# A change to a kernel

A Trainium2 kernel in Tile. Each change is traced through the code before it is run; then its result is given, and at the end why.

## The inputs

From the reference program:

~~~python
D_MODEL = 1024
BATCH = 1
SEQ = 256
DEPTH = 2
D_FF = 2816
N_EVEN = (DEPTH + 1) // 2
N_ODD = DEPTH // 2
N_ADA = 9
EPS = 1e-6
NEG_INF = -1e30
Q_BLOCK = 128
CONV_WIDTH = 512
CONV_GROUPS = 8
CONV_TAPS = 3
MLA_HEADS = 8
MLA_NOPE = 64
MLA_ROPE = 32
MLA_V = 64
Q_LORA = 256
KV_LORA = 128
ROPE_THETA = 10000.0
HY_IN = 3 * CONV_WIDTH + Q_LORA + KV_LORA + MLA_ROPE
HY_MIX = CONV_WIDTH + MLA_HEADS * MLA_V
NSA_HEADS = 16
NSA_KV_HEADS = 2
NSA_GROUP = NSA_HEADS // NSA_KV_HEADS
NSA_DK = 64
CMP_BLOCK = 32
CMP_STRIDE = 16
CMP_HID = 128
SLC_BLOCK = 64
N_SEL = 8
WINDOW = 512
FORCE_SCORE = 1e4
NSA_KV_W = 2 * NSA_KV_HEADS * NSA_DK
NSA_IN = NSA_HEADS * NSA_DK + 3 * NSA_KV_W + 3 * NSA_HEADS
HEAD_DIM = 64
MEM_DIM = D_MODEL // 4
MEM_HEADS = MEM_DIM // HEAD_DIM
MEM_LEN = 256
FOX_DIM = D_MODEL - MEM_DIM
FOX_HEADS = FOX_DIM // HEAD_DIM
CONV_DIM = D_MODEL - MEM_DIM
CONV_WIDTH_2 = 31
D_FF_2 = ((8 * D_MODEL // 3 + 127) // 128) * 128
N_EXPERTS = 8
TOP_K = 2
DEPTH_3 = 1
def setup_inputs(seed=0):
    out = dict(first_inputs(seed))
    for name, value in second_inputs(seed + 1).items():
        if name != "x":
            out[name + "_2"] = value
    for name, value in third_inputs(seed + 2).items():
        if name != "x":
            out[name + "_3"] = value
    return out
def setup_inputs(seed=0):
    import zlib
    import numpy as np
    out = dict(_drawn_inputs(seed))
    spreads = {}
    factors = {'hy_q_norm': 7.921,
     'hy_kv_norm': 8.0,
     'nsa_cmp_pe': 3.291,
     'nsa_gate_b': 6.179,
     'norm_mix_2': 4.004,
     'norm_mem_2': 8.0,
     'g_mq_2': 8.0,
     'g_mk_2': 8.0,
     'fox_g_q_2': 5.473,
     'fox_g_k_2': 4.301,
     'conv_b_in_2': 5.188,
     'conv_ln_g_2': 2.843,
     'conv_ln_b_2': 3.45,
     'q_norm_g_3': 5.06,
     'k_norm_g_3': 4.608,
     'norm_xattn_g_3': 6.756,
     'norm_mem_g_3': 4.302,
     'xq_norm_g_3': 7.039,
     'xk_norm_g_3': 6.845,
     'conv_b_3': 36.603,
     'norm_ffn_g_3': 3.67}
    for name, (base, spread) in spreads.items():
        noise = np.random.default_rng([zlib.crc32(name.encode()), seed]).standard_normal(out[name].shape)
        drawn = base * np.exp(spread * noise) if base else spread * noise
        out[name] = __import__('jax').numpy.asarray(drawn.astype(out[name].dtype))
    for name, factor in factors.items():
        out[name] = (out[name] * factor).astype(out[name].dtype)
    return out
~~~

## The kernel

This version passes the check below. Parts that the changes do not touch are left out, as marked.

~~~python
import math
from contextlib import ExitStack
import numpy as np
import concourse.bass as bass
import concourse.tile as tile
from concourse import mybir
from concourse.bass import ds
from concourse.masks import make_identity
F32 = mybir.dt.float32
F32R = mybir.dt.float32r
BF = mybir.dt.bfloat16
I32 = mybir.dt.int32
AF = mybir.ActivationFunctionType
OP = mybir.AluOpType
AX = mybir.AxisListType
PSUM = bass.MemoryType.PSUM
P = 128
D = 1024
KD = D // P
S = 256
FF = 2816
EPS = 1e-6
# ... lines 23 to 26 left out
class Packed:
    def __init__(self, nc, shapes):
# ... lines 29 to 32 left out
        for key, (shape, dtype) in shapes.items():
            n = int(np.prod(shape))
            self.aps[key] = nc.dram_tensor(f"w_{key}", (n,), mybir.dt.from_np(np.dtype(dtype)),
# ... lines 36 to 49 left out
        for key, (shape, dtype) in self.shapes.items():
# ... lines 51 to 64 left out
    first, cols = [], []
# ... lines 66 to 82 left out
        cols.append((n, 8, lambda a, n=n: chunked(a[n + "_3"][0])))
# ... lines 84 to 133 left out
class Norm:
    def __init__(self, bd, x, a, b, dst, inplace=False):
        self.bd, self.x, self.a, self.b, self.dst = bd, x, a, b, dst
        self.ss = [None, None]
        self.xn = list(x) if inplace else [None, None]
        self.inplace = inplace
    def ready(self):
        if callable(self.a):
            self.a, self.b = self.a()
    def stats(self, t, n):
# ... lines 144 to 148 left out
        sl = slice(n * 512, (n + 1) * 512)
# ... lines 150 to 155 left out
        nc.vector.tensor_scalar(v, v, EPS, None, op0=OP.add)
        return bd.rsqrt(bd.small(1, tag="r"), v, 1)
    def scale(self, t, act=False):
        bd, nc = self.bd, self.bd.nc
        r = self.factor(t)
        for n in range(2):
            sl = slice(n * 512, (n + 1) * 512)
# ... lines 163 to 166 left out
    def turn(self, t, halves=(0, 1)):
        bd, nc = self.bd, self.bd.nc
        a, b = self.a, self.b
        sl = slice(t * P, (t + 1) * P)
        hs = []
        for i in halves:
# ... lines 173 to 176 left out
            hv = bd.tmp().rearrange("p (c q) -> p c q", q=P)
# ... lines 178 to 180 left out
            else:
                for c in range(4):
# ... lines 183 to 186 left out
                    else:
                        nc.scalar.activation(hv[:, c], p[:, c * P:(c + 1) * P], AF.Identity, scale=a[:, k:k + 1],
                                             bias=b[:, k:k + 1])
            hs.append((c0, hv))
        for c0, hv in hs:
            bd.store_split((self.dst[0][:, c0:c0 + 4, sl], self.dst[1][:, c0:c0 + 4, sl]), hv)
    def all(self, t, act=False):
        for n in range(2):
            self.stats(t, n)
        self.scale(t, act)
class Twice(Norm):
    def ready(self):
        super().ready()
        self.g = self.bd.final_gains()
    def stats(self, t, n):
# ... lines 202 to 205 left out
        sl = slice(n * 512, (n + 1) * 512)
        x, y, ss = self.x[t][:, sl], self.xn[t][:, sl], self.ss[t]
        nc.vector.tensor_tensor(y, x, self.g[:, sl], op=OP.mult)
        nc.scalar.activation(bd.tmp(), x, AF.Square, accum_out=ss[:, n:n + 1])
        nc.scalar.activation(bd.tmp(), y, AF.Square, accum_out=ss[:, 2 + n:3 + n])
    def scale(self, t, act=False):
        bd, nc = self.bd, self.bd.nc
        v, ss = bd.small(2, tag="lnv"), self.ss[t]
# ... lines 214 to 218 left out
        for i, dst in enumerate((self.x[t], self.xn[t])):
            for n in range(2):
                sl = slice(n * 512, (n + 1) * 512)
                nc.vector.tensor_scalar(dst[:, sl], self.xn[t][:, sl], r[:, i:i + 1], None, op0=OP.mult)
class Router(Norm):
# ... lines 224 to 227 left out
    def scale(self, t, act=False):
        nc, g = self.bd.nc, self.g
        r = self.factor(t)
        for n in range(2):
            sl = slice(n * 512, (n + 1) * 512)
            nc.vector.scalar_tensor_tensor(self.xn[t][:, sl], self.x[t][:, sl], r, g[:, sl], op0=OP.mult, op1=OP.mult)
    def turn(self, t):
        bd, nc = self.bd, self.bd.nc
        zt = []
        for c in range(0, KD, 4):
            p = bd.transposes(self.xn[t][:, c * P:], 4)
            z = bd.tmp().rearrange("p (c q) -> p c q", q=P)
            (nc.scalar.copy if c else nc.vector.tensor_copy)(z, p)
            zt += [z[:, k] for k in range(4)]
        lp = bd.ps()
        for k, z in enumerate(zt):
            bd.mm(lp[:, :8], z, self.wr[:, k], k == 0, k == KD - 1)
# ... lines 245 to 254 left out
class Build:
    RAW, PART, SPLIT = 6, 1024, 4
    ON_DVE = (31, 31, 31, 4, 0, 0)
    def __init__(self, tc, pk, consts, out, stop=None, start=None, plan=None):
        self.tc, self.nc, self.pk, self.consts, self.result = tc, tc.nc, pk, consts, out
        self.stop, self.start = stop, start
        self.nid = 0
        self.plan, self.record = plan, []
        self.asked = self.loaded = self.cut = self.freed = 0
# ... lines 264 to 270 stand in the diff
        self.cp = ctx.enter_context(tc.tile_pool(name="cp", bufs=1))
        self.wp = ctx.enter_context(tc.tile_pool(name="wp", bufs=self.SPLIT))
        self.tp = ctx.enter_context(tc.tile_pool(name="tp", bufs=4))
        self.sp = ctx.enter_context(tc.tile_pool(name="sp", bufs=2))
        self.hp = ctx.enter_context(tc.tile_pool(name="hp", bufs=1))
        self.pp = ctx.enter_context(tc.tile_pool(name="pp", bufs=8, space=PSUM))
    def name(self, s):
        self.nid += 1
        return f"{s}_{self.nid}"
    def const(self, shape, dt, n):
        return self.cp.tile(shape, dt, tag=n, name=n)
    def tmp(self, cols=512, dt=F32, tag="tmp", bufs=None):
        kw = {} if bufs is None else {"bufs": bufs}
        return self.tp.tile([P, cols], dt, tag=tag, name=self.name(tag), **kw)
    def small(self, cols=32, dt=F32, tag="sm", bufs=2):
        return self.sp.tile([P, cols], dt, tag=tag + str(cols), name=self.name(tag), bufs=bufs)
    def ps(self):
        return self.pp.tile([P, 512], F32, tag="ps", name=self.name("ps"))
    def tile(self, pool, shape, tag, bufs=1, dt=F32):
        return pool.tile(shape, dt, tag=tag, name=self.name(tag), bufs=bufs)
    def setup(self):
        nc = self.nc
        self.x = self.const([P, 2, D], F32, "x")
# ... lines 294 to 303 left out
    def load_x(self):
        for t in range(2):
            self.nc.sync.dma_start(self.x[:, t], self.pk.flat("x", t * P * D, [[D, P], [1, D]]))
    def load(self, n, pool):
        a = self.consts[n]
        t = pool.tile(list(a.shape), F32, tag="tmp" if pool is self.tp else n, name=self.name(n))
        self.nc.gpsimd.dma_start(t, a)
        return t
    def load_row(self, key, off, n, pool, rows=P):
# ... lines 313 to 315 left out
    def load_cols(self, i, pool):
        width = sum(w for _, w, _ in COLS[i])
# ... lines 318 to 320 left out
        for n, w, _ in COLS[i]:
            self.off[n] = (o, w)
            o += w
    def col(self, n, i=None, w=1):
        o, width = self.off[n]
        return self.pcol[:, o:o + width] if i is None else self.pcol[:, o + i:o + i + w]
    def defer(self, f, wait=0):
        self.pending.append((f, wait))
    def run_pending(self, last=False):
        fs, self.pending = self.pending, []
        for f, wait in fs:
            if wait and not last:
                self.pending.append((f, wait - 1))
            else:
                f()
    def feed(self, n=1):
        for _ in range(min(n, len(self.fill))):
# ... lines 338 to 340 left out
            self.feed()
    def background(self, n=1):
        for _ in range(min(n, len(self.bg))):
            self.bg.pop(0)()
    def parts(self, n):
        return [(o, min(o + self.PART, n)) for o in range(0, n, self.PART)]
    def fetch(self, item, c0, c1):
        key, gather, n, _ = item
        t = self.wp.tile([P, self.PART], F32, tag="raw", name=self.name("raw"), bufs=self.RAW)
# ... lines 350 to 356 stand in the diff
            lim = self.freed + self.SPLIT - (0 if want is not None else spare)
            raw = self.raws.get(self.cut)
            if cut and raw and len(raw) == len(self.parts(self.plan[self.cut][2])) and self.cut < lim and \
                    (want is None or self.cut <= want):
# ... lines 361 to 367 stand in the diff
                if len(raw) == len(ps):
                    self.loaded += 1
            else:
                return
    def wtile(self, key, idx, k0, k1, cols):
        w = sum(c1 - c0 for c0, c1 in cols)
        n = (k1 - k0) * w
        assert n <= 2048
        if self.late:
            self.free(0, spare=0)
        i = self.asked
        self.asked += 1
        if self.plan is None:
            item = (key, wpiece(idx, k0, k1, cols), n, w)
            self.record.append(item)
            return self.split([self.fetch(item, *c) for c in self.parts(n)], n, w)
        assert self.plan[i][0] == key and self.plan[i][2:] == (n, w)
        self.pump(i)
        assert self.cut > i, (key, self.cut, i, self.freed)
        return self.ready.pop(i)
    def free(self, n=1, quiet=False, spare=1):
        n, self.late = n + self.late, 0
        self.freed += n
        self.pump(spare=spare)
        self.owed += n * self.rate
        if not quiet:
            n = min(int(self.owed), n + 1)
            self.owed -= n
            self.background(n)
    def split(self, parts, n, w, pool=None):
        nc = self.nc
        pool = pool or self.wp
        h = pool.tile([P, 2048], F32R, tag="wh", name=self.name("wh"))
        l = pool.tile([P, 2048], F32R, tag="wl", name=self.name("wl"))
        o = 0
        for t in parts:
            c = slice(o, o + t.shape[1])
# ... lines 405 to 410 stand in the diff
    def token_gemm(self, ps, xs, w, first, last):
        wh, wl = w
        for k, (a, b) in enumerate(xs):
            self.mm(ps, a, wh[:, k], first and k == 0, False)
            self.mm(ps, a, wl[:, k], False, False)
            self.mm(ps, b, wh[:, k], False, last and k == len(xs) - 1)
    def chunks(self, xs, k0=0, k1=None):
        k1 = xs[0].shape[1] if k1 is None else k1
        return [(xs[0][:, k], xs[1][:, k]) for k in range(k0, k1)]
    def of(self, xs, t, k0, k1):
        return [tuple(v[:, t * P:(t + 1) * P] for v in c) for c in xs[k0:k1]]
    def gemm(self, xs, groups, skew=False, half=None):
        kc = len(xs)
        outs, tiles = [], []
        for key, idx, cols in groups:
            w = sum(c1 - c0 for c0, c1 in cols)
            step = min(kc, 2048 // w)
            ps = [self.ps()[:, :w] for _ in range(2)]
            outs.append(ps)
            for k0 in range(0, kc, step):
                tiles.append((ps, key, idx, k0, min(kc, k0 + step), cols))
        if skew:
            ws = [self.wtile(key, idx, k0, k1, cols) for _, key, idx, k0, k1, cols in tiles]
        for t in range(2 if skew else 1):
            for i, (ps, key, idx, k0, k1, cols) in enumerate(tiles):
                if skew and i == len(tiles) - 1:
                    self.run_pending()
                w = ws[i] if skew else self.wtile(key, idx, k0, k1, cols)
                for u in ([t] if skew else range(2)):
                    self.token_gemm(ps[u], self.of(xs, u, k0, k1), w, k0 == 0, k1 == kc)
# ... lines 441 to 443 left out
                elif not skew or t == 1:
# ... lines 445 to 452 left out
        tiles = [(k0, k0 + 4, self.wtile(key, idx, k0, k0 + 4, cols)) for k0 in range(0, kc, 4)]
# ... lines 454 to 465 left out
    def out_steps(self, xs, key, idx, norm=None, gate=None, held=3):
        kc = len(xs)
        tiles = [(k, min(k + 2, kc)) for k in range(0, kc, 2)]
        held = min(held, len(tiles))
# ... lines 470 to 472 left out
        if gate is not None:
            gate = gate()
# ... lines 475 to 485 left out
        for i, (k0, k1) in enumerate(tiles[:-held]):
# ... lines 487 to 493 left out
            if i == 2 and gate is not None:
                row, gate = gate(), None
        ws = []
        for n in range(2):
# ... lines 498 to 503 left out
            if n == 0:
                self.run_pending()
                self.pump(spare=0)
                if gate is not None:
                    row, gate = gate(), None
# ... lines 509 to 527 left out
        for _ in self.out_steps(*args):
            pass
    def rsqrt(self, out, v, n):
# ... lines 531 to 535 left out
        a = self.small(32, F32, "rqa")[:, :n]
        if n == 1:
            h = self.small(n, F32, "rqh")
# ... lines 539 to 550 left out
    def rstd(self, x, n, junk):
        nc = self.nc
        ss = self.small(1, tag="ss")
        nc.scalar.activation(junk, x, AF.Square, accum_out=ss)
        v = self.small(1, tag="v")
        nc.vector.tensor_scalar(v, ss, 1.0 / n, EPS, op0=OP.mult, op1=OP.add)
        return self.rsqrt(self.small(1, tag="r"), v, 1)
    def store_split(self, hl, src):
        h, l = hl
        self.nc.scalar.copy(h, src)
        self.nc.vector.tensor_tensor(l, src, h.bitcast(F32), op=OP.subtract)
    def pair(self, pool, shape, tag, bufs=1):
        return tuple(pool.tile(shape, F32R, tag=tag + x, name=self.name(tag + x), bufs=bufs) for x in "hl")
    def norm(self, a, b=None):
        self.hT = self.pair(self.hp, [P, KD, S], "hT")
        return Norm(self, [self.x[:, t] for t in range(2)], a, b, self.hT)
    def ada_setup(self):
        nc = self.nc
        self.cact = self.tile(self.fp, [P, D], "cact")
# ... lines 570 to 586 stand in the diff
            self.aux_next += 1
    def ada(self, l, m):
        nc = self.nc
        while len(self.aux) < 2 and self.aux_next < self.aux_last:
            self.ada_load()
        t = self.aux.pop(0)
        c = self.mod[l][:, m:m + 1]
# ... lines 594 to 600 stand in the diff
        while self.ada_done < 72 * l + 8 * j + 8:
            self.background()
        return self.mod[l][:, 8 * j:8 * j + 8]
    def ada_norm(self, l, i):
        def gains():
            sh, sc = self.need(l, 3 * i), self.need(l, 3 * i + 1)
            a = self.small(8, tag="mg")
            self.nc.vector.scalar_tensor_tensor(a, sc, 1.0, self.col(f"norm_g{l}{i}"), op0=OP.add, op1=OP.mult)
            return a, sh
        return self.norm(gains)
    def ada_gate(self, l, i, factor):
        nc = self.nc
        g = self.need(l, 3 * i + 2)
        r = self.tile(self.fp, [P, D], "row")
        rv = r.rearrange("p (c q) -> p c q", q=P)
        for n in range(2):
            c = slice(4 * n, 4 * n + 4)
            nc.vector.tensor_tensor(rv[:, c], self.ident[:, None, :].to_broadcast([P, 4, P]),
                                    g[:, c, None].to_broadcast([P, 4, P]), op=OP.mult)
        def spread():
            for n in range(2):
                p = self.ps()
                sl = slice(n * 512, (n + 1) * 512)
                self.mm(p, self.ones, r[:, sl], True, True)
                nc.scalar.activation(r[:, sl], p, AF.Copy, scale=factor)
            return r
        return spread
    def add_rows(self, t, n, ps, gate=None):
        nc = self.nc
        x = self.x[:, t, n * 512:(n + 1) * 512]
        if gate is not None:
            y = self.tmp()
# ... lines 633 to 642 stand in the diff
                nc.scalar.activation(sa[:, :n], pa, AF.Silu)
# ... lines 644 to 650 stand in the diff
                    finish(t, pa[t], pb[t], 512, 4 * j)
            if ka == kb:
                pc, = self.gemm(xs, [(ka, ia, [(a0 + 2560, a0 + FF), (b0 + 2560, b0 + FF)])])
                pa, pb = [p[:, :256] for p in pc], [p[:, 256:] for p in pc]
            else:
                pa, pb = self.gemm(xs, [(k, i, [(o + 2560, o + FF)]) for k, i, o in ((ka, ia, a0), (kb, ib, b0))])
            for t in range(2):
                finish(t, pa[t], pb[t], 256, 20)
            self.out_gemm(self.chunks(gs), kd, idn, norm, gate)
    def transposes(self, src, n, w=P, rows=P):
        p = self.ps()
        for c in range(n):
            self.nc.tensor.transpose(p[:w, c * rows:(c + 1) * rows], src[:, c * w:(c + 1) * w],
                                     self.ident[:rows, :rows])
        return p[:w, :n * rows].rearrange("p (c q) -> p c q", q=rows)
    def turn_split(self, src, n, t, xs, c0):
        sl = slice(t * P, (t + 1) * P)
        for c in range(0, n, 4):
            m = min(4, n - c)
            p = self.transposes(src[:, c * P:], m)
            self.store_split(tuple(v[:, c0 + c:c0 + c + m, sl] for v in xs), p)
# ... lines 672 to 676 left out
    def attend_steps(self, pool, jobs):
# ... lines 678 to 688 left out
        def scores(u):
            nk, causal = u["nk"], u["job"]["causal"]
            s = u["s"] = self.ps()
            m, scale, bank = len(u["sub"]), u["job"]["scale"], u["bank"]
# ... lines 693 to 696 left out
            for i in range(0, m, w):
                q, k, _ = u["sub"][i]
# ... lines 699 to 713 left out
            for i in range(m):
                nc.scalar.activation(e[:, i * nk:(i + 1) * nk], s[:, i * nk:(i + 1) * nk], AF.Exp, bias=mx[:, i:i + 1],
                                     scale=scale, accum_out=bank["sums"][:, u["g"] + i:u["g"] + i + 1])
        def turn(u, i):
            n = len(u["sub"]) * u["nk"] // P
            p = self.transposes(u["e"], n)
            et = self.tile(pool, [P, 512], "et", 3)
            u["et"] = et[:, :n * P].rearrange("p (c q) -> p c q", q=P)
            if i % 2:
                nc.scalar.copy(u["et"], p)
            else:
                nc.vector.tensor_copy(u["et"], p)
        def values(u):
            bank, dv, nb = u["bank"], u["job"]["dv"], u["nk"] // P
            if bank["o"] is None:
                bank["o"] = self.ps()
            for i, (_, _, v) in enumerate(u["sub"]):
                c = (u["g"] + i) * dv
                for b in range(nb):
                    self.mm(bank["o"][:, c:c + dv], u["et"][:, i * nb + b], v(b), b == 0, b == nb - 1)
            if u["end"]:
                n, sums, h0 = bank["n"], bank["sums"], bank["h0"]
                r = self.small(n, tag="rec")
                if u["job"].get("guard"):
                    nc.vector.tensor_scalar(sums, sums, 1e-20, None, op0=OP.max)
                nc.vector.reciprocal(r, sums)
                u["job"]["out"](h0, h0 + n, bank["o"][:, :n * dv].rearrange("p (h d) -> p h d", d=dv), r)
# ... lines 741 to 756 left out
        for _, f in late:
# ... lines 758 to 764 left out
    def attend_out(self, pool, jobs, xs, key, idx, norm=None, gate=None):
        self.out = self.out_steps(xs, key, idx, norm, gate, 4)
        self.attend(pool, jobs)
        for _ in self.out:
# ... lines 769 to 791 left out
        return self.rsqrt(self.small(m, tag="hr"), v, m)
# ... lines 793 to 838 left out
    def memory_rows(self, key):
        ms = [self.tmp(D, F32, "xn", 2) for _ in range(2)]
# ... lines 841 to 851 left out
        xs = self.chunks(hT)
        for g, cols in groups:
# ... lines 854 to 865 left out
    def memory_2(self, n):
        nc = self.nc
        for i in range(2):
            k = self.kept[i][:, :512]
            v = self.kept[i][:, 512:]
            def finish(_, ps, i=i, k=k, v=v):
                kt, vt = self.tmp(), self.tmp()
                for t in range(2):
                    nc.scalar.copy(vt[:, t * S:(t + 1) * S], ps[t][:, S:])
                nc.gpsimd.dma_start(v, vt)
                ys = self.head_norm([p[:, :S] for p in ps], 4)
                def turn():
                    for t in range(2):
                        self.head_T(ys[t], 4, self.col(f"g_mk{i}"), kt.rearrange("p (j q) -> p j q", j=2), t)
                    nc.gpsimd.dma_start(k, kt)
                self.defer(turn, 1)
# ... lines 882 to 886 left out
    def memory_3(self, n):
        nc = self.nc
        def finish(g, ps):
            for t, y in enumerate(self.cross_norm(ps)):
                def turn(t=t, y=y):
                    k = self.tmp()
                    self.cross_T(y, "xk_norm_g", k.rearrange("p (c q) -> p c q", c=4), 0, 0)
                    d = self.kept3[:, g * D:(g + 1) * D].rearrange("p (c q) -> p c q", c=4)
                    nc.gpsimd.dma_start(d[:, :, t * P:(t + 1) * P], k.rearrange("p (c q) -> p c q", c=4))
                self.defer(turn, 1)
# ... lines 897 to 903 left out
    def memory_3_values(self):
        nc = self.nc
        hT = self.pair(self.hp, [P, KD, S], "hT")
# ... lines 907 to 909 left out
        def finish(g, ps):
            for t in range(2):
                v = self.tmp()
                (nc.scalar.copy if t else nc.vector.tensor_copy)(v, ps[t])
                o = 2 * D + t * D + g * 512
                nc.gpsimd.dma_start(self.kept3[:, o:o + 512], v)
# ... lines 916 to 918 left out
    def memories(self, *which):
        for i in which:
            if i == 2:
                steps = self.memory_3_values()
            else:
# ... lines 924 to 927 left out
                steps = f(n)
# ... lines 929 to 945 left out
    def cross_norm(self, xs):
# ... lines 947 to 949 left out
        for k, x in enumerate(xs):
            y = self.tmp()
            for h in range(2):
                o, i, s = y[:, h * 256:(h + 1) * 256], x[:, h * 256:(h + 1) * 256], r[:, 2 * k + h:2 * k + h + 1]
                if h:
                    nc.scalar.activation(o, i, AF.Copy, scale=s)
# ... lines 956 to 959 left out
    def cross_T(self, y, g, dst, c0, t):
        p = self.transposes(y, 4)
        d = dst[:, c0:c0 + 4, t * P:(t + 1) * P]
        if t:
            for c in range(4):
                self.nc.scalar.activation(d[:, c], p[:, c], AF.Copy, scale=self.col(g, c % 2))
        else:
            self.nc.vector.tensor_tensor(d.rearrange("p (h c) q -> p h c q", c=2), p.rearrange("p (h c) q -> p h c q", c=2),
                                         self.col(g, 0, 2)[:, None, :, None].to_broadcast([P, 2, 2, P]), op=OP.mult)
    def memory_kv(self, i, pool):
        st = self.tile(pool, [P, 2, 2, S], "mkv")
        self.nc.gpsimd.dma_start(st.rearrange("p j t q -> p (j t q)"), self.kept[i])
        return st[:, 0], st[:, 1]
    def memory_job(self, t, mq, mk, mv, o, done=None):
        row = lambda h: slice((h // 2) * 64, (h // 2) * 64 + 64)
        heads = [(mq[row(h), h % 2, t * P:(t + 1) * P], mk[row(h), h % 2], lambda b, h=h: mv[:, b, h * 64:(h + 1) * 64])
                 for h in range(4)]
        return {"t": t, "heads": heads, "scale": 0.125, "causal": False, "dv": 64, "out": self.scaled_out(o, 64),
                "done": done}
# ... lines 979 to 985 stand in the diff
        xs = self.chunks(self.hT)
        with ExitStack() as ctx:
            outer = ctx.enter_context(tc.tile_pool(name=self.name("hy"), bufs=1))
            conv = self.pair(outer, [P, 4, S], "conv")
            qT = self.tile(outer, [96, 8, S], "qT")
            kT = self.tile(outer, [96, 8, S], "kT")
            v = self.tile(outer, [P, 2, 8, 64], "v")
            with tc.tile_pool(name=self.name("hyi"), bufs=1) as pool:
# ... lines 994 to 996 left out
                ms = self.small(4, tag="ms")
                cn = [self.tmp() for _ in range(2)]
                parts = (slice(0, 256), slice(256, 384))
                for t in range(2):
                    for j, c in enumerate(parts):
                        nc.scalar.activation(cn[t][:, c], low[t][:, c], AF.Square, accum_out=ms[:, 2 * j + t:2 * j + t + 1])
                for j, n in enumerate((256, 128)):
                    nc.vector.tensor_scalar(ms[:, 2 * j:2 * j + 2], ms[:, 2 * j:2 * j + 2], 1 / n, EPS, op0=OP.mult, op1=OP.add)
                r = self.rsqrt(self.small(4, tag="msr"), ms, 4)
                for t in range(2):
                    for j, c in enumerate(parts):
                        rt = r[:, 2 * j + t:2 * j + t + 1]
                        if j:
                            nc.scalar.activation(cn[t][:, c], low[t][:, c], AF.Copy, scale=rt)
                        else:
                            nc.vector.tensor_scalar(cn[t][:, c], low[t][:, c], rt, None, op0=OP.mult)
                    nc.scalar.copy(cn[t][:, 384:416], low[t][:, 384:416])
# ... lines 1014 to 1016 left out
                def turn():
                    for t in range(2):
                        p = self.transposes(cn[t], 3)
                        h = self.tmp()
                        for c in range(3):
                            g = self.col("hy_q_norm", c) if c < 2 else self.col("hy_kv_norm", 0)
                            nc.scalar.activation(h[:, c * P:(c + 1) * P], p[:, c], AF.Copy, scale=g)
                        sl = slice(t * P, (t + 1) * P)
                        self.store_split((cs[0][:, :, sl], cs[1][:, :, sl]),
                                         h[:, :384].rearrange("p (c q) -> p c q", q=P))
# ... lines 1027 to 1065 left out
            with tc.tile_pool(name=self.name("hya"), bufs=1) as pool:
# ... lines 1067 to 1075 left out
    def nsa(self, norm):
        tc, nc = self.tc, self.nc
        xs = self.chunks(self.hT)
        with ExitStack() as ctx:
            outer = ctx.enter_context(tc.tile_pool(name=self.name("ns"), bufs=1))
# ... lines 1081 to 1093 left out
            with tc.tile_pool(name=self.name("nsi"), bufs=1) as pool:
# ... lines 1095 to 1099 left out
                def keys(j, t, src):
                    y = (self.tmp() if j else self.tile(pool, [P, 512], "ks", 2))[:, :S].rearrange("p (g i d) -> p g i d", g=2, i=2)
                    nc.vector.tensor_copy(y, src.rearrange("p (g d) -> p g d", g=2)[:, :, None, :].to_broadcast([P, 2, 2, 64]))
                    def turn():
                        p = self.transposes(y.rearrange("p g i d -> p (g i d)"), 2)
                        nc.vector.tensor_copy(kT[:64, j, :, 0, t * P:(t + 1) * P], p[:64])
                        nc.scalar.copy(kT[64:, j, :, 1, t * P:(t + 1) * P], p[64:])
# ... lines 1107 to 1134 left out
                steps = self.compress(cw, blk, w2, kc, vc, own)
# ... lines 1136 to 1150 left out
            with tc.tile_pool(name=self.name("nsa"), bufs=1) as pool:
# ... lines 1152 to 1155 left out
                    o = self.fp.tile([P, D], F32, tag="aux", name=self.name("o"), bufs=3)
# ... lines 1157 to 1183 left out
        last, self.aux_last = self.aux_last, 0
        while self.aux:
            self.background()
        self.aux_last = last
        return [self.compress_weight(b) for b in range(3)]
    def compress_weight(self, b):
        w = self.fp.tile([P, D], F32, tag="aux", name=self.name("cw"), bufs=3)
# ... lines 1191 to 1203 left out
        nc.scalar.activation(e, hid, AF.Exp, scale=-1.0)
# ... lines 1205 to 1234 left out
        nc.scalar.activation(e, e, AF.Exp, scale=0.125)
# ... lines 1236 to 1252 left out
    def fox(self, norm):
        tc, nc = self.tc, self.nc
        xs = self.chunks(self.hT)
        with ExitStack() as ctx:
            outer = ctx.enter_context(tc.tile_pool(name=self.name("fx"), bufs=1))
# ... lines 1258 to 1262 left out
            with tc.tile_pool(name=self.name("fxi"), bufs=1) as pool:
# ... lines 1264 to 1297 left out
                def turn(y, dst, g, t):
                    f = y.rearrange("p h d -> p (h d)")
                    for h in range(0, 12, 4):
                        tr = self.transposes(f[:, h * 66:], 4, 66)
                        d = dst[:, h:h + 4, t * P:(t + 1) * P]
                        if h == 4:
                            nc.vector.tensor_scalar(d, tr, g, None, op0=OP.mult)
                        else:
                            nc.scalar.activation(d, tr, AF.Copy, scale=g)
# ... lines 1307 to 1349 left out
    def conformer(self, norm):
        tc, nc = self.tc, self.nc
        xs = self.chunks(self.hT)
        with ExitStack() as ctx:
            outer = ctx.enter_context(tc.tile_pool(name=self.name("cf"), bufs=1))
# ... lines 1355 to 1410 left out
                def turn():
                    b = [self.ps() for _ in range(2)]
                    for t in range(2):
                        for i in range(4):
                            o = (i // 2) * S + t * P
                            nc.tensor.transpose(b[i % 2][:, o:o + P], ys[t][:, i * P:(i + 1) * P], self.ident)
                    for c in range(2):
                        glu(4 + c, b[c][:, :S], b[c][:, S:])
                    for t in range(2):
                        self.head_T(ms[t], 4, self.col("g_mq1"), mq, t)
                    self.refill(self.attend_steps(pool, jobs), 10)
# ... lines 1422 to 1491 left out
        gate, pos = (self.tile(outer, [P, 2, 8], n) for n in ("gat", "pos"))
        most = self.tile(outer, [P, 1], "most", dt=I32)
        lg, rank, mask = rt.lg, rt.rank, rt.mask
        with tc.tile_pool(name=self.name("rt"), bufs=1) as pool:
# ... lines 1496 to 1526 left out
    def gather(self, pool, zs, slot, pos, mask, gate, n, bufs=2):
# ... lines 1528 to 1532 left out
        of = oh.bitcast(F32)
# ... lines 1534 to 1557 left out
        steps = [hot] + [lambda k=k: chunk(k) for k in range(KD)] + [back]
        return (xt, sg, ot), steps
    def experts(self, pool, todo, hooks=None):
# ... lines 1561 to 1563 left out
        def up(e, j):
            xs, _, _, weights = todo[e]
# ... lines 1566 to 1579 left out
            def turn():
                self.store_split(hs, self.transposes(g, 4))
            self.defer(turn)
        def down(e, j):
# ... lines 1584 to 1593 left out
            if j == 6:
                _, sg, ot, _ = todo[e]
# ... lines 1596 to 1615 left out
    def moe(self):
        tc, nc = self.tc, self.nc
        with ExitStack() as ctx:
            outer = ctx.enter_context(tc.tile_pool(name=self.name("moe"), bufs=1))
            slot = self.load("slot", outer)
            zs, mask, gate, pos, most = self.route(outer)
            with tc.tile_pool(name=self.name("moi"), bufs=1) as pool:
                todo, hooks = [], {}
                def prepare(e0):
                    es = (e0, e0 + 1)
                    (xt, sg, ot), steps = self.gather(pool, zs, slot, *([a[:, :, e] for e in es] for a in (pos, mask, gate)), 2)
                    for i, e in enumerate(es):
# ... lines 1628 to 1632 left out
                        sl = slice(i * P, (i + 1) * P)
# ... lines 1634 to 1636 left out
                steps = prepare(0)
# ... lines 1638 to 1642 left out
                for e0 in (2, 4, 6):
                    def first(e0=e0):
                        steps = prepare(e0)
# ... lines 1646 to 1667 left out
                        t = self.tile(pool, [P, c1 - c0], "raw", 2)
# ... lines 1669 to 1690 left out
                ys.append(self.tile(pool, [P, 512], "py", 2))
# ... lines 1692 to 1704 left out
    def third_mix(self, norm):
        tc, nc = self.tc, self.nc
        xs = self.chunks(self.hT)
        with ExitStack() as ctx:
            outer = ctx.enter_context(tc.tile_pool(name=self.name("tm"), bufs=1))
# ... lines 1710 to 1713 left out
            with tc.tile_pool(name=self.name("tmi"), bufs=1) as pool:
# ... lines 1715 to 1725 left out
                def half(t, ps):
                    r = self.head_rstd(ps, 8, 64)
                    for i, dst in enumerate((qT, kT)):
# ... lines 1729 to 1739 left out
                        def turn(z=z, dst=dst):
                            nc.scalar.copy(dst[:, :, t * P:(t + 1) * P], self.transposes(z.rearrange("p h d -> p (h d)"), 4))
# ... lines 1742 to 1744 left out
                steps = self.pooling(pu, mix, pool, means)
# ... lines 1746 to 1751 left out
            with tc.tile_pool(name=self.name("tma"), bufs=1) as pool:
# ... lines 1753 to 1761 left out
    def cross(self, norm):
        tc, nc = self.tc, self.nc
        xs = self.chunks(self.hT)
        with ExitStack() as ctx:
            outer = ctx.enter_context(tc.tile_pool(name=self.name("xa"), bufs=1))
# ... lines 1767 to 1771 left out
            def half(t, ps):
                for i, y in enumerate(self.cross_norm(ps)):
                    def turn(i=i, y=y):
                        self.cross_T(y, "xq_norm_g", qT, 4 * i, t)
# ... lines 1776 to 1781 left out
            with tc.tile_pool(name=self.name("xaa"), bufs=1) as pool:
# ... lines 1783 to 1792 left out
    def conv_ffn(self):
        tc, nc = self.tc, self.nc
        xs = self.chunks(self.hT)
        with tc.tile_pool(name=self.name("cff"), bufs=1) as pool:
            gs = self.pair(pool, [P, FF // P, S], "gT")
            cols = lambda j: [(o + j * 256, o + j * 256 + 256) for o in (0, FF)]
            def finish(j, ps):
                ys = {}
                for c in range(2):
                    for half in range(2):
                        f, p = 22 * half + 2 * j + c, ps[half][:, c * S:(c + 1) * S]
                        y = ys[c, half] = self.tile(pool, [P, S], "cy", 4)
                        nc.scalar.activation(y, p, AF.Identity, scale=self.col("conv_w3", 88 + f), bias=self.col("conv_b3", f))
                        for k in (1, 0):
                            n = 2 - k
                            nc.vector.scalar_tensor_tensor(y[:, n:], p[:, :S - n], self.col("conv_w3", 44 * k + f), y[:, n:],
                                                           op0=OP.mult, op1=OP.add)
                for c in range(2):
                    a, b = ys[c, 0], ys[c, 1]
                    nc.scalar.activation(a, a, AF.Silu)
                    nc.vector.tensor_tensor(a, a, b, op=OP.mult)
                    self.store_split((gs[0][:, 2 * j + c], gs[1][:, 2 * j + c]), a)
            for j, p in enumerate(self.gemm(xs, [("w_up_3", 0, cols(j)) for j in range(2)], True)):
# ... lines 1816 to 1818 left out
                def turn(j=j, ys=ys):
                    ps = [self.ps() for _ in range(2)]
                    for t in range(2):
                        for i in range(4):
                            o = (i % 2) * S + t * P
                            nc.tensor.transpose(ps[i // 2][:, o:o + P], ys[t][:, i * P:(i + 1) * P], self.ident)
                    finish(j, ps)
                self.defer(turn, j)
            for j in range(2, FF // 256):
                ps = [self.ps() for _ in range(2)]
                outs = [ps[half][:, c * S:(c + 1) * S] for half in range(2) for c in range(2)]
                self.channel_gemm(xs, "w_up_3", 0, cols(j), outs)
                finish(j, ps)
            self.out_gemm(self.chunks(gs), "w_down_3", 0)
    def final_gains(self):
        self.need(1, 8)
        g = self.fp.tile([P, D], F32, tag="aux", name="final_g", bufs=3)
        self.nc.gpsimd.dma_start(g, self.pk.flat("final_g", 0, [[0, P], [1, D]]))
        return g
    def second_norm(self):
        if not self.block:
            return self.norm(self.col("norm_mix0"))
        self.hT = self.pair(self.hp, [P, KD, S], "hT")
        def gains():
            a = self.small(8, tag="mg")
            self.nc.vector.tensor_copy(a, self.col("norm_mix0"))
            return a, None
        return Twice(self, [self.x[:, t] for t in range(2)], gains, None, self.hT)
    def whole_norm(self, n):
        n.ready()
        n.all(0)
        for half in range(2):
            n.stats(1, half)
        n.turn(0)
# ... lines 1853 to 1874 stand in the diff
                sl = slice(n * 512, (n + 1) * 512)
                self.nc.sync.dma_start(self.result[t * P:(t + 1) * P, sl], self.x[:, t, sl])
    def run(self):
        nc, tc = self.nc, self.tc
        norms = {"x01": lambda: self.ada_norm(0, 0), "x02": lambda: self.ada_norm(0, 1), "x03": lambda: self.ada_norm(0, 2),
                 "x11": lambda: self.ada_norm(1, 0), "x12": lambda: self.ada_norm(1, 1), "x13": lambda: self.ada_norm(1, 2),
                 "y01": self.second_norm, "y02": lambda: self.norm(self.col("norm_ffn0")),
                 "y11": lambda: self.norm(self.col("norm_mix1")), "y12": self.router,
                 "z1": lambda: self.norm(self.col("norm_mix_g")),
                 "z2": lambda: self.norm(self.col("norm_xattn_g")), "z3": lambda: self.norm(self.col("norm_ffn_g"))}
        first = [("x01", lambda n: self.first_ffn(0, 0, n)), ("x02", self.hybrid), ("x03", lambda n: self.first_ffn(0, 2, n)),
# ... lines 1886 to 1888 left out
        order = [n for n, _ in first + others]
        alone = {"z1", self.start} - {None, "x01"}
        self.done, self.block = False, self.start in order[:6] or self.start is None
        def go(steps):
            for n, f in steps:
                if self.start is not None and n != self.start:
# ... lines 1895 to 1903 left out
        none = lambda: None
        with ExitStack() as ctx:
            self.pools(ctx)
            ctx.enter_context(tc.manual_schedule())
            self.dp = ctx.enter_context(tc.tile_pool(name="dp", bufs=1, space=bass.MemoryType.DRAM))
            self.kept = [self.dp.tile([P, D], F32, tag=f"m{i}", name=f"kept{i}") for i in range(2)]
            self.kept_h = [self.dp.tile([P, KD * S], F32, tag=f"h{i}", name=f"kept_h{i}") for i in range(2)]
            self.kept3 = self.dp.tile([P, 4 * D], F32, tag="m3", name="kept3")
# ... lines 1912 to 1920 stand in the diff
                if self.start in order[5:]:
                    self.memories(0)
                go(first)
            with tc.tile_pool(name="op", bufs=1) as pool:
                self.load_cols(1, pool)
                if self.start in order[7:]:
                    self.memories(1)
                if self.start in order[9:]:
                    self.memories(2)
                go(others[:2])
                with tc.tile_pool(name="rp", bufs=1) as self.rp:
                    go(others[2:4])
                go(others[4:])
                self.run_pending()
                self.dump()
_INS = ['x', 'c', 'positions', 'ada_w', 'ada_b', 'norm_g', 'final_g', 'ff_w13', 'ff_w2', 'hy_w_in', 'hy_conv_w',
# ... lines 1937 to 1944 left out
def trace(nc, inputs, plan, stop=None, dbg=None):
# ... lines 1946 to 1948 left out
    for i in range(2):
        consts[f"pcol{i}"] = np.concatenate([f(inputs) for _, _, f in COLS[i]], 1)
    aps = {n: nc.dram_tensor(f"k_{n}", a.shape, mybir.dt.from_np(a.dtype), kind="ExternalInput").ap()
           for n, a in consts.items()}
    out = nc.dram_tensor("out", (S, D), F32, kind="ExternalOutput").ap()
    with tile.TileContext(nc) as tc:
        b = Build(tc, pk, aps, out, stop, dbg, plan)
# ... lines 1956 to 1961 left out
def build(nc, inputs, stop=None, dbg=None):
    import concourse.bacc as bacc
    plan = trace(bacc.Bacc("TRN2", target_bir_lowering=False, num_devices=1), inputs, None, stop, dbg)
# ... lines 1965 to 1973 left out
~~~

## The check

Each version is built for the chip and then run in the instruction-level simulator with its race detector on. The run must end, and the outputs must be finite and agree with the reference within bounds. A version can fail by a data race, a semaphore race, a deadlock, NaN or inf, wrong values, a read of memory that it has not written, or a refusal by the build. The simulator fills memory that was never written with NaN and refuses most reads of bytes that still belong to an earlier tile. Tile gives a tile its slot at its first write; tiles of one tag take their slots in the order in which the code first writes them, while other ready work may be reordered; a deadlock over slots is found when the kernel is built.

## Change 1, to the kernel above

~~~diff
--- before.py
+++ after.py
@@ -264,7 +264,7 @@
         self.raws, self.ready = {}, {}
         self.bg, self.pending, self.fill = [], [], []
         self.owed = self.rate = self.late = 0
-        self.out = self.early = None
+        self.out = self.early = self.between = None
         self.on_pool = False
     def pools(self, ctx):
         tc = self.tc
@@ -350,7 +350,7 @@
         src = self.pk.take(key, P, c1 - c0, lambda a: gather(a).reshape(P, n)[:, c0:c1])
         self.nc.sync.dma_start(t[:, :c1 - c0], src)
         return t[:, :c1 - c0]
-    def pump(self, want=None, spare=1, cut=True):
+    def pump(self, want=None, spare=1, cut=True, room=RAW):
         if self.plan is None:
             return
         while True:
@@ -361,7 +361,7 @@
                 del self.raws[self.cut]
                 self.ready[self.cut] = self.split(raw, *self.plan[self.cut][2:4])
                 self.cut += 1
-            elif self.loaded < len(self.plan) and sum(map(len, self.raws.values())) < self.RAW:
+            elif self.loaded < len(self.plan) and sum(map(len, self.raws.values())) < room:
                 item, raw = self.plan[self.loaded], self.raws.setdefault(self.loaded, [])
                 ps = self.parts(item[2])
                 raw.append(self.fetch(item, *ps[len(raw)]))
@@ -405,6 +405,9 @@
             nc.scalar.copy(h[:, c], t)
             (nc.gpsimd if self.on_pool else nc.vector).tensor_tensor(l[:, c], t, h[:, c].bitcast(F32), op=OP.subtract)
             o = c.stop
+            if self.between is not None:
+                f, self.between = self.between, None
+                f()
         return (h[:, :n].rearrange("p (k w) -> p k w", w=w), l[:, :n].rearrange("p (k w) -> p k w", w=w))
     def mm(self, out, lhsT, rhs, start, stop):
         self.nc.tensor.matmul(out, lhsT, rhs, start=start, stop=stop)
@@ -570,17 +573,16 @@
         nc.sync.dma_start(self.cact, self.pk.flat("c", 0, [[0, P], [1, D]]))
         nc.scalar.activation(self.cact, self.cact, AF.Silu)
         self.mod = [self.tile(self.fp, [P, 72], f"mod{l}") for l in range(2)]
-        self.bg = [lambda l=l, m=m: self.ada(l, m) for l in range(2) for j in (0, 1, 2, 3, 4, 5, 6, 7, 8)
-                   for m in range(8 * j, 8 * j + 8)]
+        self.ada_order = [(0, m) for c in range(8) for m in (8 + c, c)] + [(i // 72, i % 72) for i in range(16, 144)]
+        self.bg = [lambda l=l, m=m: self.ada(l, m) for l, m in self.ada_order]
         self.ada_done = 0
         self.aux = []
         self.aux_next, self.aux_last = 0, 144
     def ada_load(self):
         i = self.aux_next
-        if i < self.aux_last and (len(self.aux) < 3 or i < 16 and self.early is not None):
-            l, m = divmod(i, 72)
-            pool, bufs = (self.early, 12) if self.early is not None and i < 16 else (self.fp, 3)
-            t = pool.tile([P, D], F32, tag="aux", name=self.name("aux"), bufs=bufs)
+        if i < self.aux_last and (len(self.aux) < 3 or i < 16 and self.early):
+            l, m = self.ada_order[i]
+            t = self.early[i % 8] if self.early and i < 16 else self.fp.tile([P, D], F32, tag="aux", name=self.name("aux"), bufs=3)
             a = self.pk.take("ada_w", P, D, lambda a: np.ascontiguousarray(a[l][:, m * P:(m + 1) * P].T))
             self.nc.sync.dma_start(t, a)
             self.aux.append(t)
@@ -594,7 +596,7 @@
         nc.vector.scalar_tensor_tensor(t, t, 1.0, self.cact, op0=OP.mult, op1=OP.mult, accum_out=c)
         self.ada_done += 1
         self.ada_load()
-        if m % 8 == 7:
+        if m % 8 == 7 and (l or m > 15):
             s = slice(m - 7, m + 1)
             nc.vector.tensor_tensor(self.mod[l][:, s], self.mod[l][:, s], self.col(f"ada_b{l}", m - 7, 8), op=OP.add)
     def need(self, l, j):
@@ -633,10 +635,13 @@
             nc.vector.tensor_tensor(y, ps, gate[:, n * 512:(n + 1) * 512], op=OP.mult)
             ps = y
         nc.vector.tensor_tensor(x, ps, x, op=OP.add)
-    def ffn(self, ka, ia, a0, kb, ib, b0, kd, idn, norm=None, gate=None):
+    def ffn(self, ka, ia, a0, kb, ib, b0, kd, idn, norm=None, gate=None, lead=False):
         nc, tc = self.nc, self.tc
-        xs = self.chunks(self.hT)
         with tc.tile_pool(name=self.name("ffn"), bufs=1) as pool:
+            if lead:
+                steps = self.lead(pool, ka, ia, [(o + 512 * j, o + 512 * j + 512) for j in range(2) for o in (a0, b0)])
+                ps = next(steps)
+            xs = self.chunks(self.hT)
             gs = self.pair(pool, [P, FF // P, S], "gT")
             def finish(t, pa, pb, n, c0):
                 sa = self.tmp()
@@ -644,7 +649,12 @@
                 g = self.tmp()
                 nc.vector.tensor_tensor(g[:, :n], sa[:, :n], pb, op=OP.mult)
                 self.defer(lambda: self.turn_split(g, n // P, t, gs, c0))
-            for j in range(5):
+            for t in range(2 if lead else 0):
+                self.run_pending()
+                for j in range(2):
+                    finish(t, ps[2 * j], ps[2 * j + 1], 512, 4 * j)
+                ps = next(steps, None)
+            for j in range(2 if lead else 0, 5):
                 groups = [(k, i, [(o + 512 * j, o + 512 * j + 512)]) for k, i, o in ((ka, ia, a0), (kb, ib, b0))]
                 pa, pb = self.gemm(xs, groups, j == 0)
                 for t in range(2):
@@ -979,7 +989,8 @@
     def first_ffn(self, l, i, norm):
         f = 0 if i == 0 else 1
         self.rate = {(0, 0): 1.65, (0, 2): 1.25, (1, 0): 1.25, (1, 2): 0.5}[l, i]
-        self.ffn("ff_w13", (l, f), 0, "ff_w13", (l, f), FF, "ff_w2", (l, f), norm, lambda: self.ada_gate(l, i, 0.5))
+        self.ffn("ff_w13", (l, f), 0, "ff_w13", (l, f), FF, "ff_w2", (l, f), norm, lambda: self.ada_gate(l, i, 0.5),
+                 l == i == 0)
         self.rate = 0
     def hybrid(self, norm):
         tc, nc = self.tc, self.nc
@@ -1853,22 +1864,65 @@
         n.scale(1)
         self.pump()
         self.defer(lambda: n.turn(1))
-    def begin(self):
-        n = self.ada_norm(0, 0)
-        with self.tc.tile_pool(name="early", bufs=1) as self.early:
+    def lead(self, pool, key, idx, cols):
+        nc = self.nc
+        self.norm(None)
+        xs = self.chunks(self.hT)
+        with ExitStack():
+            space = [self.tile(pool, [P, FF // P * S], f"gT{i}") for i in "hl"]
+            self.early = [v[:, i:i + D] for v, n in zip(space, (3, 5)) for i in range(0, n * D, D)]
+            xT = space[0][:, 3 * D:].rearrange("p (k s) -> p k s", s=S)[:, :KD]
+            self.load_x()
             self.ada_setup()
-            for i in range(12):
+            for i in range(8):
                 self.ada_load()
-                if i == 2:
-                    self.load_x()
+                if i % 2:
+                    self.pump(cut=False, room=min(i + 1, self.RAW))
+            a, b, one = (self.small(8, tag=n) for n in ("mg", "mg", "lm"))
+            nc.gpsimd.tensor_scalar(one, self.col("ada_b0", 8, 8), 1.0, None, op0=OP.add)
+            def gains(c):
+                self.background(2)
+                i = slice(c, c + 1)
+                nc.vector.tensor_scalar(a[:, i], self.mod[0][:, 8 + c:9 + c], one[:, i], self.col("norm_g00", c), op0=OP.add, op1=OP.mult)
+                nc.vector.tensor_scalar(b[:, i], self.mod[0][:, i], self.col("ada_b0", c), None, op0=OP.add)
+            xn = [self.tmp(D, F32, "xn", 2) for _ in range(2)]
+            ss, v = self.small(4, tag="ms"), self.small(2, tag="lnv")
             for t in range(2):
-                self.background(6)
-                n.all(t, True)
-            self.pump(cut=False)
-            n.ready()
-        n.turn(0)
-        self.pump()
-        n.turn(1)
+                for n in range(2):
+                    sl = slice(n * 512, (n + 1) * 512)
+                    nc.scalar.activation(xn[t][:, sl], self.x[:, t, sl], AF.Square, accum_out=ss[:, 2 * t + n:2 * t + n + 1])
+            nc.vector.tensor_tensor(v, ss[:, 0::2], ss[:, 1::2], op=OP.add)
+            nc.vector.tensor_scalar(v, v, 1.0 / D, EPS, op0=OP.mult, op1=OP.add)
+            r = self.rsqrt(self.small(2, tag="lnr"), v, 2)
+            for n in range(2):
+                sl = slice(n * 512, (n + 1) * 512)
+                nc.scalar.activation(xn[0][:, sl], self.x[:, 0, sl], AF.Copy, scale=r[:, :1])
+                nc.vector.tensor_scalar(xn[1][:, sl], self.x[:, 1, sl], r[:, 1:], None, op0=OP.mult)
+            gains(0)
+            for n in range(2):
+                for t in range(2):
+                    p = self.transposes(xn[t][:, n * 512:], 4)
+                    (nc.vector.tensor_copy if t else nc.scalar.copy)(xT[:, 4 * n:4 * n + 4, t * P:(t + 1) * P], p)
+            ps = [[self.ps() for _ in cols] for _ in range(2)]
+            for c in range(KD):
+                if c:
+                    gains(c)
+                def between():
+                    hv, i = self.tmp()[:, :S], slice(c, c + 1)
+                    nc.scalar.activation(hv, xT[:, c], AF.Identity, scale=a[:, i], bias=b[:, i])
+                    self.store_split(xs[c], hv)
+                self.between = between
+                w = self.wtile(key, idx, c, c + 1, cols)
+                for t in range(2):
+                    for g, p in enumerate(ps[t]):
+                        self.token_gemm(p, self.of(xs, t, c, c + 1), tuple(v[:, :, g * 512:(g + 1) * 512] for v in w),
+                                        c == 0, c == KD - 1)
+                    if c == KD - 1:
+                        if t == 0:
+                            self.early = None
+                        yield ps[t]
+                self.freed += 1
+                self.pump(cut=c > KD - 3)
     def dump(self):
         for t in range(2):
             for n in range(2):
@@ -1912,9 +1966,7 @@
             self.setup()
             with tc.tile_pool(name="fp", bufs=1) as self.fp:
                 self.load_cols(0, self.fp)
-                if self.start in (None, "x01"):
-                    self.begin()
-                else:
+                if self.start not in (None, "x01"):
                     self.load_x()
                     if self.start in order[1:6]:
                         self.ada_setup()
~~~

### Trace

**Step 1. The diff, hunk by hunk.**
- `__init__`: adds `self.between = None`.
- `pump`: adds `room=RAW`, a cap on the number of raw parts loaded.
- `split`: after the first part's copy and subtraction, runs `self.between` once and clears it.
- `ada_setup`: `ada_order` takes (0,8),(0,0),(0,9),(0,1)… for sixteen items, then (0,16) onward.
- `ada_load`: the first sixteen items go to `self.early[i % 8]`, the rest to tag `aux` in `fp`, 3 buffers.
- `ada`: the bias add is skipped for layer 0, m up to 15.
- `ffn`: gains `lead`. Groups j = 0,1 come from the generator, then j = 2..4 from `gemm`. `gs` takes tags `gTh`, `gTl`.
- `first_ffn`: passes `l == i == 0`.
- `begin` is replaced by `lead`, which uses `space` on tags `gTh`/`gTl`, tiles `xn`, `ms`, `lnv`, `mg`, `lm`, eight PSUM tiles, and `hT`.
- `run`: no longer calls `begin`.

**Step 2. Do the regions of `space` fit and stay disjoint?** Each tile has 22·256 = 5632 columns. In `space[0]`, early blocks cover 0..3071, and `space[0][:, 3 * D:]` viewed as 10 chunks and cut to 8 gives `xT` at 3072..5119. In `space[1]`, five blocks cover 0..5119. That makes eight blocks, matching `i % 8`, and none overlaps `xT`.

**Step 3. Do the modulation loads come in the right order?** Eight loads fill early[0..7]. `ada` 0 pops block 0, multiplies, and `ada_load` puts item 8 into block 0. That write-after-read is inside one tile, which Tile tracks. `ada` 7 loads item 15. At `ada` 8 the list has 7 left and i = 16, so nothing loads. After `ada` 13 two are left and item 16 goes to `fp`. Eight calls of `gains`, each with `background(2)`, consume exactly sixteen. `gains(c)` reads `mod[0]` columns 8+c and c, which those two calls have just written. The skipped bias enters through `one` = 1 + ada_b0[8+c] and through `b`. The values match (1 + sc)·g and sh.

**Step 4. Does `need` still count correctly?** `need(0, 2)` waits for 24 done. After the first sixteen the order is the old one, so columns 16..23 are done and their bias is added at m = 23, where `m > 15` holds. This closes.

**Step 5. Can `gs` and `space` deadlock on tags `gTh`/`gTl`?** `gs` is first written by `turn_split` in `run_pending` at t = 1 of the new `ffn` loop. By then the generator has given its second yield, so every `gains` and every printed reader of `xT` that is due in time has been traced. This holds only if `between` ran for each c before that point, which the next steps examine.

**Step 6. PSUM.** Four tiles hold two transposed halves for two t. After them `ps` takes 2·4 = 8 tiles, with `bufs=8`. The transpose tiles are read and released before the matmuls need their slots. No further `self.ps()` occurs until the first yield. Then `finish` reads `ps[0]`, and t = 1's matmuls go to tiles already held. The first `turn_split` asks for a bank after `finish(0)` has read `ps[0]`. No cycle appears.

**Step 7. Is the weight order right?** `cols` lists (a0,j0),(b0,j0),(a0,j1),(b0,j1), each 512 wide. So w = 2048 and n = 2048 for one k, within the assertion. Two parts of 1024 each. `finish` takes `ps[2 * j]` and `ps[2 * j + 1]`, a and b of j. This agrees.

**Step 8. Who writes `xs[c]` before the matmuls of c?** Only `between` does, by `self.store_split(xs[c], hv)`. It is called only inside `split`. In the pass with a plan and with `self.late` at 0, as it is here, `wtile` calls `split` only by `self.pump(i)`, and only if item i is not yet cut. So the question is whether item c can be cut before `wtile` for c.

First trip, c = 0: the earlier pumps had `cut=False`, so `self.cut` = 0. `between` is set, and `wtile` runs `pump(0)`: lim = 0 + 4, cut 0 ≤ want 0. `split` runs and calls `between` after its first part. `xs[0]` is written before the matmuls. Then `self.freed += 1` and `pump(cut=False)`, since 0 > 5 is false. Nothing is cut.

Middle trip, c = 4: `self.cut` = 4, `pump(4)` cuts item 4 and `between` runs. The ending pump has `cut=False`, as does the one at c = 5.

Trip c = 6: `wtile` cuts item 6, `between` runs, `self.cut` = 7. At the end `freed` = 7, and `self.pump(cut=c > KD - 3)` is `cut=6 > 5`, true. Then lim = 7 + 4 - 1 = 10, `want` is None. Item 7's two raw parts are among the six loaded ahead, or are loaded by the same loop. The test `self.cut < lim` reads 7 < 10, so item 7 is split here, and items 8 and 9 follow. `self.between` is None during all of them, because c = 6 has consumed its hook.

Last trip, c = 7: `between` is set anew. `wtile` runs `pump(7)` with `self.cut` = 10. The condition `self.cut <= want` is 10 ≤ 7, false; the loop cuts nothing and returns. `assert self.cut > i` holds with 10 > 7, and `self.ready.pop(7)` returns the weights. `split` was never entered, so `between` has not run.

**Step 9. What follows.** `token_gemm` for t = 0 and t = 1 reads `xs[7]`, chunk 7 of both `hT` tiles, with no earlier write. After the second yield, `freed` = 8, lim = 11, and the ending pump cuts item 10. Its `split` runs the stale hook, which writes chunk 7 only after all the matmuls that needed it. Tile keeps the traced order of these conflicting accesses, so that write is later than the read.

`hT` is the first tile of its tag in `hp` for a full run, and `hp` has stayed open since `pools`. No printed earlier line writes those bytes. They are never-written memory, which the simulator holds as NaN.

The trace with `plan` None does not show this: there `wtile` calls `self.split` directly every time, so the hook runs for all eight c.

Step 5 also needs correcting. The stale hook reads `xT` in `space[0]`, after `turn_split` of t = 0 has already asked for the slot of `gs` on tag `gTh`. A slot conflict there is a second, later consequence of the same fault.

**Step 10. Remaining places.** `nc.gpsimd.tensor_scalar` for `one` works on SBUF only. `store_split` and the activations take SBUF operands or PSUM reads on ScalarE and VectorE, which the Trainium skill permits. `room=min(i + 1, self.RAW)` gives 2, 4, 6, 6, within the six raw buffers.

**Step 11. Weighing.** The pump at c = 6 cuts item 7 on every schedule, since this is decided while the code is traced. The first fault should be the matmul of c = 7 reading unwritten `hT` bytes. A slot cycle on `gTh` is a less direct possibility. The forecast is a read of memory never written.

Verdict before the run: it reads memory that it has not written, or goes out of bounds (chance of passing: 5 in 100).

### Result

The version deadlocked.

~~~text
DeadlockException: Deadlock detected!
Tile gTh_88_554 (needed by I-581, InstTensorCopy from kernel.py::563) is waiting for a slot of tag 'gTh' of pool 'ffn_2' (bufs=1); all of that tag's slots are held by gTh_5_107.
Tile raw_103_608 (needed by I-609, InstDMACopy from kernel.py::351) is waiting for a slot of tag 'raw' of pool 'wp' (bufs=6); all of that tag's slots are held by raw_80_522, raw_81_524, raw_82_526, raw_83_528, raw_84_530, raw_85_532.
If the tiles on a line above must be live at the same time, raise bufs= for their tag or give some of them another tag.
  line 2023, in kernel: arrays = build(nc, inputs)
  line 2017, in build: return trace(nc, inputs, plan, stop, dbg)
  line 2006, in trace: with tile.TileContext(nc) as tc:
~~~

## Trying a fix

Steps 8 and 9: the c = 6 pump cuts item 7, so the last hook runs late. `gTh_88_554`, the copy of line 563, waits for `gTh_5_107`, whose `xT` that hook reads afterwards. `raw_103_608` likely queues behind. The pump must leave item 7 to `wtile`.

~~~diff
--- before.py
+++ after.py
@@ -1923,5 +1923,5 @@
                         yield ps[t]
                 self.freed += 1
-                self.pump(cut=c > KD - 3)
+                self.pump(cut=c > KD - 2)
     def dump(self):
         for t in range(2):
~~~

With KD = 8 the pump of c = 6 cuts nothing, so `pump(7)` splits item 7 and runs its hook before the matmuls and before `gs` is written. The pump after the second yield then cuts items 8, 9 and 10 under lim = 11, with no hook left and at most three weight pairs open. The remaining risk is a second fault in left-out lines, such as the dispatch of x01 in `run`, which the build failure hid. Chance of passing: 88 in 100.

The patched version passed the check.

The run confirms that keeping item 7 for `wtile` removes the deadlock and hides no second fault that the check finds; the patched version was not run on a chip. The patch cures the fault. It gives up the cutting ahead of items 7, 8 and 9 at the end of trip 6. Running a still armed hook straight after `wtile` would be another place to mend. Whether the `raw` wait merely queues behind was not tested alone.

## Why change 1 failed

A slot of a tag with `bufs=1` passes to the next tile only after the last use of the tile that holds it, so tracing every use of `space[0]` before the first write of `gs` avoids this deadlock. The message shows that the hook's later read was not moved ahead of that write. Before the change `begin` filled `hT` through `n.turn`, the early loads had a pool of their own, and in the printed lines `gs` was the only user of its tags.

On a chip. The build stops while the instructions are being ordered, so no program exists and nothing reaches a chip.

The trace in hindsight. Steps 8 and 9 found the cause. The error is the ranking in step 11, which put the read of unwritten `hT` first and called the slot cycle "a less direct possibility". What was not followed is when each fault can be met: the check's text states that a deadlock over slots is found when the kernel is built, whereas this read of unwritten `hT` bytes needs a run.

Step 5 closed the tag question on a condition left open, and step 9 corrected it. Step 8 is right that items 8 and 9 follow item 7 in trip 6's pump, but the argument needs only item 7.

The trace's other fault, chunk 7 read before it is written, was not reached by the run of the failing version; the patched version lacks it, since the hook now runs inside `wtile` for every chunk.

To carry over. When a hook is fired by a routine that prefetching may already have run, check every trip, the last included, for a hook left armed, and see whether its late reads hold a slot that a newer tile of the same tag needs. Rank a slot cycle found at build ahead of any fault that needs a run.
